# A change to a kernel

A Trainium2 kernel in raw Bass. Each change is traced through the code before it is run; then its result is given, and at the end why.

## The inputs

From the reference program:

~~~python
D_MODEL = 1024
BATCH = 1
SEQ = 512
DEPTH = 2
N_HEADS = 8
Q_LORA = 256
KV_LORA = 128
QK_NOPE = 64
QK_ROPE = 32
QK_DIM = QK_NOPE + QK_ROPE
V_DIM = 64
ATTN_WIDTH = N_HEADS * V_DIM
ROPE_THETA = 10000.0
Q_BLOCK = 128
D_SSM = 512
GROUP_CH = 16
N_GROUPS = D_SSM // GROUP_CH
STATE = 64
DT_MIN = 0.001
DT_MAX = 0.1
D_FF = ((8 * D_MODEL + 3 * 256 - 1) // (3 * 256)) * 256
IN_COLS = Q_LORA + KV_LORA + QK_ROPE + D_SSM + 2 * D_MODEL
EPS = 1e-6
kernel_name = "mla_s5_gated_hybrid_encoder"
_drawn_inputs = setup_inputs
def setup_inputs(seed: int = 0) -> dict:
    key = jax.random.key(seed)
    ks = jax.random.split(key, 32)
    def nrm(k, shape, fan_in):
        return jax.random.normal(k, shape, jnp.float32) * (fan_in ** -0.5)
    def gain(k, shape):
        return 1.0 + 0.02 * jax.random.normal(k, shape, jnp.float32)
    L = DEPTH
    n_idx = jnp.arange(STATE, dtype=jnp.float32)
    lam_re = -0.5 + 0.01 * jax.random.normal(ks[15], (L, 2, N_GROUPS, STATE), jnp.float32)
    lam_im = math.pi * n_idx + 0.01 * jax.random.normal(ks[16], (L, 2, N_GROUPS, STATE), jnp.float32)
    log_dt = jax.random.uniform(ks[17], (L, 2, N_GROUPS), jnp.float32,
                                minval=math.log(DT_MIN), maxval=math.log(DT_MAX))
    return {
        "x": jax.random.normal(ks[0], (BATCH, SEQ, D_MODEL), jnp.float32),
        "norm1_g": gain(ks[1], (L, D_MODEL)),
        "w_in": nrm(ks[2], (L, D_MODEL, IN_COLS), D_MODEL),
        "q_lat_g": gain(ks[3], (L, Q_LORA)),
        "w_uq": nrm(ks[4], (L, Q_LORA, N_HEADS * QK_DIM), Q_LORA),
        "kv_lat_g": gain(ks[5], (L, KV_LORA)),
        "w_uk": nrm(ks[6], (L, KV_LORA, N_HEADS * QK_NOPE), KV_LORA),
        "w_uv": nrm(ks[7], (L, KV_LORA, N_HEADS * V_DIM), KV_LORA),
        "q_norm_g": gain(ks[8], (L, QK_DIM)),
        "k_norm_g": gain(ks[9], (L, QK_DIM)),
        "w_attn_up": nrm(ks[10], (L, ATTN_WIDTH, D_MODEL), ATTN_WIDTH),
        "ssm_lam_re": lam_re,
        "ssm_lam_im": lam_im,
        "ssm_log_dt": log_dt,
        "ssm_b_re": nrm(ks[11], (L, 2, N_GROUPS, STATE, GROUP_CH), 2 * GROUP_CH),
        "ssm_b_im": nrm(ks[12], (L, 2, N_GROUPS, STATE, GROUP_CH), 2 * GROUP_CH),
        "ssm_c_re": nrm(ks[13], (L, 2, N_GROUPS, GROUP_CH, STATE), 2 * STATE),
        "ssm_c_im": nrm(ks[14], (L, 2, N_GROUPS, GROUP_CH, STATE), 2 * STATE),
        "ssm_d": jax.random.normal(ks[18], (L, D_SSM), jnp.float32),
        "w_glu": nrm(ks[19], (L, D_SSM, 2 * D_MODEL), D_SSM),
        "w_o": nrm(ks[20], (L, D_MODEL, D_MODEL), D_MODEL),
        "norm2_g": gain(ks[21], (L, D_MODEL)),
        "w_ffn_gate": nrm(ks[22], (L, D_MODEL, D_FF), D_MODEL),
        "w_ffn_up": nrm(ks[23], (L, D_MODEL, D_FF), D_MODEL),
        "w_ffn_down": nrm(ks[24], (L, D_FF, D_MODEL), D_FF),
    }
def setup_inputs(seed=0):
    import zlib
    import numpy as np
    out = dict(_drawn_inputs(seed))
    spreads = {}
    factors = {'norm1_g': 7.756,
     'q_lat_g': 8.0,
     'kv_lat_g': 8.0,
     'q_norm_g': 8.0,
     'k_norm_g': 8.0,
     'ssm_lam_re': 8.0,
     'ssm_b_re': 3.269,
     'ssm_b_im': 3.287,
     'ssm_c_re': 3.261,
     'ssm_c_im': 3.247,
     'norm2_g': 2.679}
    for name, (base, spread) in spreads.items():
        noise = np.random.default_rng([zlib.crc32(name.encode()), seed]).standard_normal(out[name].shape)
        drawn = base * np.exp(spread * noise) if base else spread * noise
        out[name] = jnp.asarray(drawn.astype(out[name].dtype))
    for name, factor in factors.items():
        out[name] = (out[name] * factor).astype(out[name].dtype)
    return out
~~~

## The kernel

This version passes the check below. Parts that the changes do not touch are left out, as marked.

~~~python
from contextlib import ExitStack
import numpy as np
import concourse.bass as bass
from concourse import mybir
ALU = mybir.AluOpType
ACT = mybir.ActivationFunctionType
AX = mybir.AxisListType
F32 = mybir.dt.float32
F32R = mybir.dt.float32r
P = 128
D_MODEL, SEQ, DEPTH = 1024, 512, 2
HEADS, QK, NOPE, ROPE, VD = 8, 96, 64, 32, 64
Q_LORA, KV_LORA = 256, 128
D_SSM, GCH, STATE = 512, 16, 64
D_FF = ((8 * D_MODEL + 3 * 256 - 1) // (3 * 256)) * 256
EPS = 1e-6
THETA = 10000.0
KT = D_MODEL // P
TT = SEQ // P
QC, LC = Q_LORA // P, (Q_LORA + KV_LORA) // P
LAT = Q_LORA + KV_LORA + ROPE
HALF = ROPE // 2
PAIRS = HEADS // 2
UNITS = 2 * TT
FB = D_FF // P
CHUNK = P // GCH
NCH = SEQ // CHUNK
BLOCKS = D_SSM // P
BG = P // GCH
PG = BG // 2
C8 = PG * 2
NPW = CHUNK + 1
KW = (2 * CHUNK - 1) * GCH
HC = D_MODEL // 2
S_U, S_LAT, S_GATE, S_ATT, S_UP, S_GLU, S_WO, S_FFN, S_DOWN = 0, 4, 8, 24, 28, 32, 40, 48, 92
SLABS = 116
RING = 4
STAGES = 2
AHEAD = 3
DOWN_SLABS = 12
C32 = BLOCKS * C8
PAR = 3 * C32 + 2 * C32 * GCH
DEEP = 3
QKV = 2 * (QK + NOPE + VD)
QKC = 2 * (QK + NOPE)
GCOLS = 2 * KT + LC
SM_SCALE = 1.0 / float(np.sqrt(QK))
MAGIC = 12582912.0
TWO_PI = 2 * np.pi
PI_A, PI_B = 6.28125, 0.00193500518798828125
PI_C = TWO_PI - PI_A - PI_B
PI_IN = 3.1415925
def build(nc, xT, stream, gcols, gqk, grows, dskip, params, cmat, rope, ident_in, out):
    with ExitStack() as ctx:
        def sem(name):
            return ctx.enter_context(nc.semaphore(name))
        def sb(name, shape, dt=F32):
            return ctx.enter_context(nc.sbuf_tensor(name, shape, dt))
        X = sb("X", [P, KT, SEQ])
# ... lines 60 to 71 left out
        SS = sb("SS", [P, SEQ])
        RS = sb("RS", [P, SEQ])
# ... lines 74 to 81 left out
        KD = sb("KD", [GCH, BG * GCH])
        KR = sb("KR", [P, TT, ROPE])
# ... lines 84 to 87 left out
        ARENA = 109 * 1024
        ctx.enter_context(nc.sbuf_tensor("arena", [P, ARENA // 4 + 8], F32))
        class Region:
            def __init__(self, at):
                self.at = at
            def take(self, name, shape, dt=F32):
                size = int(np.prod(shape[1:])) * 4
                size = (size + 31) // 32 * 32
                assert self.at + size <= ARENA, (name, self.at, size)
                t = nc.alloc_sbuf_tensor_at(name, shape, dt, offset=arena_at + self.at)
                self.at += size
                return t
        XGB = KT * SEQ * 4 * 2
# ... lines 101 to 114 left out
        LZ = r.take("LZ", [P, TT, LAT])
        U = r.take("U", [P, BG, NCH])
        Call = r.take("Call", [P, BLOCKS, 2, C8 * GCH])
        rot = r.take("rot", [P, 3, C32])
        pwc = r.take("pwc", [P, 2, C32, NPW])
        pwi = r.take("pwi", [P, 2, C32, CHUNK])
        BB = r.take("BB", [P, 2, C32, GCH])
        BBb = r.take("BBb", [P, 2, C8, GCH])
        tmpp = r.take("tmpp", [P, 2, C8 // 2, P])
        BPI = r.take("BPI", [P, 2, C8, P])
        work_at = r.at
        work = r.take("work", [P, 2, C8 * NPW * GCH])
        in_at = r.at
        InT = r.take("InT", [P, 2, C8, P])
        CP = r.take("CP", [P, 2, C8, NPW * GCH])
        TR = r.take("TR", [P, 2, C8, NCH])
        decay = r.take("decay", [P, C8, NCH])
        S = r.take("S", [P, 2, C8, NCH])
        Toep = r.take("Toep", [P, BG, P])
        Kf = Region(work_at).take("Kf", [GCH, BG, KW])
        r2 = Region(in_at)
        RV = r2.take("RV", [P, 2, C8 * NCH])
        RT = r2.take("RT", [P, 2, C8 * NCH])
        Yb = Region(in_at).take("Yb", [NCH, CHUNK, P])
        Yt = SS
        r2 = Region(in_at)
        par = r2.take("par", [P, PAR])
        small = r2.take("small", [P, 26, C32])
        pwr = r2.take("pwr", [P, 2, C32, NPW])
        uT = Region(r.at - BG * P * 4).take("uT", [P, CHUNK, NCH])
        r = Region(XGB)
        qks = r.take("qks", [P, TT, 5 * VD])
# ... lines 147 to 149 left out
        QW = r.take("QW", [P, TT, 2, QK])
        KW_ = r.take("KW_", [P, TT, 2, QK])
# ... lines 152 to 162 left out
        r = Region(XGB)
        yT = r.take("yT", [P, BLOCKS, CHUNK, NCH])
        gel = r.take("gel", [P, 2, SEQ])
        gyh = r.take("gyh", [P, BLOCKS, SEQ], F32R)
# ... lines 167 to 175 left out
        u_scr = nc.dram_tensor("u_scr", [BLOCKS, CHUNK, P, NCH], F32).ap()
        y_scr = nc.dram_tensor("y_scr", [BLOCKS, P, SEQ], F32).ap()
        ps = ctx.enter_context(nc.psum_tensor("ps", [P, 8, SEQ], F32))
# ... lines 179 to 209 left out
        trig_ready = sem("trig_ready")
        bpi_ready = sem("bpi_ready")
        cp_ready = sem("cp_ready")
        inT_ps = sem("inT_ps")
        inT_ready = sem("inT_ready")
        k_ps = sem("k_ps")
# ... lines 216 to 265 left out
        TURN = ((0, 0), (2, 1), (1, 6), (3, 7))
# ... lines 267 to 282 left out
        def _(pool):
# ... lines 284 to 286 left out
            def remainder(n, s):
                pool.wait_ge(wh_ready, n + 1)
                pool.wait_ge(slab_done, n + 1)
                pool.tensor_tensor(wl[:, s, :], stage[:, s % STAGES, :], wh[:, s, :].bitcast(F32),
                                   ALU.subtract).then_inc(wl_ready, 1)
            with pool.Fori(0, DEPTH) as l:
                for n in range(S_GATE):
                    remainder(SLABS * l + n, n % RING)
                def s5(b, more):
                    for j in range(4):
                        remainder(SLABS * l + S_GATE + 4 * b + j, j)
                        if more and j in (1, 2):
                            half = j - 1
                            if half == 0:
                                pool.wait_ge(inT_ps, BLOCKS * l + b + 2)
                                pool.sem_inc(pool_entered, 1)
                            c0 = C8 // 2 * half
                            sh = [P, C8 // 2, CHUNK, GCH]
                            cols = bass.ds(C8 * (b + 1) + c0, C8 // 2)
                            o = [BPI[:, r, c0:c0 + C8 // 2, :].rearrange("p c (s g) -> p c s g", g=GCH)
                                 for r in range(2)]
                            w = [pwi[:, r, cols, :][:, :, :, None].broadcast_to(sh) for r in range(2)]
                            a = [BB[:, r, cols, :][:, :, None, :].broadcast_to(sh) for r in range(2)]
                            t = [tmpp[:, r].rearrange("p c (s g) -> p c s g", g=GCH) for r in range(2)]
                            pool.tensor_tensor(o[0], a[0], w[0], ALU.mult)
# ... lines 312 to 315 left out
                            pool.tensor_tensor(o[0], o[0], t[0], ALU.subtract)
                            pool.tensor_tensor(o[1], o[1], t[1], ALU.add).then_inc(bpi_ready, 1)
                            pool.drain()
                with pool.Fori(0, BLOCKS - 1) as b:
# ... lines 320 to 323 left out
                def normed(n):
                    pool.wait_ge(qk_inv, n + 1)
                    pool.sem_inc(pool_entered, 1)
                    r2 = [ast[:, c, :].rearrange("p (t h) -> p t h", h=2) for c in range(2)]
                    pool.tensor_tensor(QW[:], qkv[:, :, 0:2 * QK].rearrange("p t (h q) -> p t h q", h=2),
                       r2[0][:, :, :, None].broadcast_to([P, TT, 2, QK]), ALU.mult)
                    pool.tensor_tensor(KW_[:, :, :, 0:NOPE], qkv[:, :, 2 * QK:QKC].rearrange("p t (h q) -> p t h q", h=2),
                       r2[1][:, :, :, None].broadcast_to([P, TT, 2, NOPE]), ALU.mult)
                    pool.tensor_tensor(KW_[:, :, :, NOPE:QK], KR[:, :, None, :].broadcast_to([P, TT, 2, ROPE]),
                       r2[1][:, :, :, None].broadcast_to([P, TT, 2, ROPE]), ALU.mult)
                    pool.drain()
                def rotated():
                    q1, q2 = QW[:, :, :, NOPE:NOPE + HALF], QW[:, :, :, NOPE + HALF:QK]
                    cs = [ctab[:, c, :, None, :].broadcast_to([P, TT, 2, HALF]) for c in range(4)]
                    for o, a, w in ((0, q1, cs[0]), (1, q2, cs[1]), (2, q2, cs[2]), (3, q1, cs[3])):
                        pool.tensor_tensor(rt[:, o], a, w, ALU.mult)
                    pool.drain()
                    pool.tensor_tensor(q1, rt[:, 0], rt[:, 1], ALU.subtract)
                    pool.tensor_tensor(q2, rt[:, 2], rt[:, 3], ALU.add)
                    pool.drain().then_inc(qk_ready, 1)
                def v_rest(n):
                    pool.wait_ge(vh_ready, n + 1)
                    pool.tensor_tensor(vl[:], qkv[:, :, QKC:QKV], vh[:].bitcast(F32), ALU.subtract).then_inc(v_ready, 1)
# ... lines 347 to 357 left out
        def _(act):
            def copy(o, i, **kw):
                return act.activation(o, i, ACT.Copy, **kw)
            def split(l, n, j):
                act.wait_ge(staged[j % STAGES], 16 * (SLABS // STAGES * l + 1) + 8 * (n - j % STAGES))
                act.wait_ge(slab_done, SLABS * l + n + 1)
                copy(wh[:, j, :], stage[:, j % STAGES, :]).then_inc(wh_ready, 1)
# ... lines 365 to 369 left out
            with act.Fori(0, DEPTH) as l:
# ... lines 371 to 388 left out
                act.activation(small[:, 7, :], small[:, 1, :], ACT.Exp)
                act.activation(rot[:, 0, :], small[:, 1, :], ACT.Exp, scale=float(CHUNK))
                act.activation(small[:, 9, :], small[:, 3, :], ACT.Sin)
                act.activation(rot[:, 1, :], small[:, 4, :], ACT.Sin)
# ... lines 393 to 411 left out
                def squares_of_latents():
                    act.drain()
                    for t in range(TT):
                        act.activation(lsq[:, t, 0:Q_LORA], LZ[:, t, 0:Q_LORA], ACT.Square, accum_out=lst[:, 0, t:t + 1])
                        act.activation(lsq[:, t, Q_LORA:LC * P], LZ[:, t, Q_LORA:LC * P], ACT.Square,
                                       accum_out=lst[:, 1, t:t + 1])
                        act.activation(lsq[:, t, LC * P:LAT], LZ[:, t, LC * P:LAT], ACT.Square,
                                       accum_out=kss[:, t:t + 1])
                    act.drain()
                    act.activation(lst[:, 0, :], lst[:, 0, :], ACT.Sqrt, bias=eps[:], scale=1.0 / Q_LORA)
                    act.activation(lst[:, 1, :], lst[:, 1, :], ACT.Sqrt, bias=eps[:], scale=1.0 / KV_LORA).then_inc(lat_rms, 1)
                act.wait_ge(u_sent, 64 * l + 64)
                def s5(b, first=False):
                    act.dma_start(U[:].rearrange("p g k -> p (g k)"),
                                  u_scr[b].rearrange("s (c g) k -> (s c) (g k)", g=BG)).then_inc(u_loaded, 16)
                    act.wait_ge(inT_ps, BLOCKS * l + b + 2)
                    for c in range(2):
                        for h in range(2):
# ... lines 430 to 432 left out
                    for j in range(4):
                        split(l, S_GATE + AHEAD + 4 * b + j, (AHEAD + j) % RING)
                        if j == 1:
# ... lines 436 to 441 left out
                            act.wait_ge(k_ready, BLOCKS * l + b + 1)
                            for s in range(CHUNK):
                                at = (CHUNK - 1 - s) * GCH
                                act.dma_start(Toep[s * GCH:(s + 1) * GCH, :, :], Kf[:, :, at:at + P])\
                                   .then_inc(toep_loaded, 16)
                        if j == 3:
                            act.wait_ge(y_done, BLOCKS * l + b + 2)
                            for gi in range(2):
                                last = copy(Yb[:].rearrange("k s (g c) -> k g s c", c=GCH)[:, gi::2, :, :],
                                            ps[0:NCH, 2 + gi, :].rearrange("k (g s c) -> k g s c", s=CHUNK, c=GCH))
                            last.then_inc(y_copied, 1)
                        if j == 3 and first:
# ... lines 454 to 469 left out
                def raw(n, t):
                    act.wait_ge(qkv_ps, TT * n + t + 1)
                    copy(qkv[:, t, :], ps[:, 6 + t % 2, 0:QKV]).then_inc(qkv_copied, 1)
                def squares(n):
                    act.wait_ge(qkv_copied, TT * n + TT)
                    act.activation(qks[:], qkv[:, :, 0:QKC], ACT.Square).then_inc(qk_sq, 1)
                def root(n):
                    act.wait_ge(qk_ss, n + 1)
                    act.activation(ast[:], ast[:], ACT.Sqrt, bias=eps[:], scale=1.0 / QK).then_inc(qk_rms, 1)
                def turned(n):
                    for i, (c, bank) in enumerate(TURN):
                        act.wait_ge(qkT_ps, 4 * n + i + 1)
                        copy(qkTh[:, c, :], ps[0:QK, bank, :], scale=gcol2[:, c // 2:c // 2 + 1]).then_inc(qkTh_ready, 1)
# ... lines 483 to 503 left out
                                 ps[:, 2 + v % 2, :].rearrange("p (t q) -> p t q", q=P)).then_inc(pTh_ready, 1)
                        if not last:
                            if u == TT:
                                squares(n + 1)
                            if u == 1 + TT:
                                root(n + 1)
                        elif u in (1, 3, 5):
                            split(l, S_UP + u // 2, u // 2)
                    if not last:
                        turned(n + 1)
                    act.wait_ge(pv_done, 4 * n + 4)
                    copy(oTh[0:VD, hp, :], ps[0:VD, 4, :])
                    copy(oTh[VD:P, hp, :], ps[VD:P, 5, :]).then_inc(oh_ready, 1)
                    if not last:
                        copy(vh[:], qkv[:, :, QKC:QKV]).then_inc(vh_ready, 1)
                for t in range(TT):
                    raw(PAIRS * l, t)
                squares(PAIRS * l)
                copy(vh[:], qkv[:, :, QKC:QKV]).then_inc(vh_ready, 1)
                root(PAIRS * l)
                turned(PAIRS * l)
                with act.Fori(0, PAIRS - 1) as hp:
                    units(hp, False)
                units(PAIRS - 1, True)
                act.wait_ge(o_ready, PAIRS * l + PAIRS + 1)
                act.wait_ge(y_sent, 16 * (BLOCKS * l + BLOCKS + 1))
                act.dma_start(yT[:].rearrange("p b s k -> p b (s k)"),
                              y_scr.rearrange("b p n -> p b n")).then_inc(y_loaded, 16)
                for j in range(4):
                    split(l, S_UP + AHEAD + j, (AHEAD + j) % RING)
                    if j == 0:
                        act.wait_ge(y_loaded, 16 * l + 16)
                    if j >= 2:
                        act.wait_ge(gy_ready, BLOCKS * l + j - 1)
                    act.activation(gel[:, j % 2, :].rearrange("p (k s) -> p s k", s=CHUNK), yT[:, j, :, :],
                                   ACT.Gelu_apprx_tanh).then_inc(gelu_ready, 1)
                with act.Fori(0, KT // 4) as i:
                    for j in range(4):
                        m = 4 * i + j
                        split(l, S_GLU + AHEAD + m, (AHEAD + j) % RING)
                        act.wait_ge(slab_done, RING + SLABS * l + S_GLU + 1 + m)
                        act.wait_ge(mix_ready, KT * l + m + 1)
                        act.activation(sig[:, j % 2, :], ps[:, 5 + 2 * (j % 2), :], ACT.Sigmoid).then_inc(sig_ready, 1)
                with act.Fori(0, KT // 4) as i:
                    for j in range(4):
                        m = 4 * i + j
                        split(l, S_WO + AHEAD + m, (AHEAD + j) % RING)
                        act.wait_ge(xm_ready, KT * l + m + 5)
                        act.wait_ge(x2_ready, KT * l + m + 1)
                        copy(xg2h[:, m, :], X[:, m, :], scale=gcol[:, bass.ds(m + KT, 1)])
                        act.activation(sq[:, j % 2, :], X[:, m, :], ACT.Square).then_inc(x2h_ready, 1)
                act.wait_ge(stat_ready, 2 * l + 2)
                act.activation(RS[:], ps[:, 0, :], ACT.Sqrt, bias=eps[:], scale=1.0 / D_MODEL).then_inc(rms_ready, 1)
                with act.Fori(0, FB // 2) as i:
                    for j in range(4):
                        split(l, S_FFN + AHEAD + 4 * i + j, (AHEAD + j) % RING)
                        if j % 2:
                            b = j // 2
                            act.wait_ge(gn_ready, FB * l + 2 * i + (b + 1))
                            act.activation(act1[:, b, :], act1[:, b, :], ACT.Silu).then_inc(silu_ready, 1)
                            act.wait_ge(hid_ready, FB * l + 2 * i + (b + 1))
                            copy(hidh[:, 2 * i + b, :], hid[:, b, :]).then_inc(hidh_ready, 1)
                with act.Fori(0, 5) as i:
                    for j in range(4):
                        split(l, S_DOWN + AHEAD + 4 * i + j, (AHEAD + j) % RING)
                split(l, SLABS - 1, RING - 1)
        @block.vector
        def _(dve):
            tt, ts, stt, cp = dve.tensor_tensor, dve.tensor_scalar, dve.scalar_tensor_tensor, dve.tensor_copy
            MUL, ADD, SUB = ALU.mult, ALU.add, ALU.subtract
            def complex_product(o, a, b, t):
                tt(o[0], a[0], b[0], MUL)
                tt(o[1], a[0], b[1], MUL)
                tt(t[0], a[1], b[1], MUL)
                tt(t[1], a[1], b[0], MUL)
                dve.drain()
                tt(o[0], o[0], t[0], SUB)
                return tt(o[1], o[1], t[1], ADD)
            for s, n in ((gate_free, 2), (o_ready, 1), (up_free, 4), (mix_ready, 2), (xm_ready, 4), (x2_ready, 2), (ffn_free, 2)):
                dve.sem_inc(s, n)
            dve.wait_ge(x_loaded, 16 * KT)
            dve.sem_inc(x_ready, KT)
            with dve.Fori(0, DEPTH) as l:
                for k in range(KT):
                    dve.wait_ge(xh_ready, KT * l + k + 1)
                    stt(xgl[:, k, :], X[:, k, :], gcol[:, k:k + 1], xgh[:, k, :].bitcast(F32), MUL, SUB)
                    if k == 0:
                        cp(SS[:], sq[:, 0, :]).then_inc(xg_ready, 1)
                    else:
                        tt(SS[:], SS[:], sq[:, k % 2, :], ADD).then_inc(xg_ready, 1)
                    dve.drain()
                f = lambda i, n=1: small[:, i, :] if n == 1 else small[:, i:i + n, :]
                lre, lim = par[:, 0:C32], par[:, C32:2 * C32]
                Bv = par[:, 3 * C32:PAR].rearrange("p (r c g) -> p r c g", r=2, c=C32)
                dve.wait_ge(dt_ready, l + 1)
                tt(f(1), lre, f(0), MUL)
                tt(f(13), lim, f(0), MUL)
                dve.drain()
                ts(f(14), f(13), float(CHUNK), None, MUL)
                dve.drain()
                ts(f(15, 2), f(13, 2), 1.0 / TWO_PI, MAGIC, MUL, ADD)
                dve.drain()
                ts(f(15, 2), f(15, 2), MAGIC, None, SUB)
                dve.drain()
                for c in (PI_A, PI_B, PI_C):
                    stt(f(13, 2), f(15, 2), -c, f(13, 2), MUL, ADD)
                    dve.drain()
                ts(f(3, 2), f(13, 2), PI_IN, -PI_IN, ALU.min, ALU.max)
                dve.drain()
                ts(f(5, 2), f(3, 2), -1.0, None, MUL)
                dve.drain()
                tt(f(5, 2), f(5, 2), f(3, 2), ALU.min)
                dve.drain()
                ts(f(5, 2), f(5, 2), TWO_PI / 4, None, ADD).then_inc(ang_ready, 1)
                dve.wait_ge(rms_ready, 2 * l + 1)
                dve.reciprocal(RS[:], RS[:]).then_inc(rs_ready, 1)
                dve.drain()
                def turns(b, tmp):
                    cols = bass.ds(C8 * b, C8)
                    cp(TR[:, 0, :, 0], rot[:, 2, cols])
                    cp(TR[:, 1, :, 0], rot[:, 1, cols])
                    cp(decay[:], rot[:, 0, cols][:, :, None].broadcast_to([P, C8, NCH]))
                    dve.drain()
                    dve.memset(decay[:, :, 0], 0.0)
                    m = 1
                    while m < NCH:
                        w = [TR[:, r, :, m - 1:m].broadcast_to([P, C8, m]) for r in range(2)]
                        a = [TR[:, r, :, 0:m] for r in range(2)]
                        o = [TR[:, r, :, m:2 * m] for r in range(2)]
                        t = [tmp[:, r, 0:C8 * m].rearrange("p (c m) -> p c m", m=m) for r in range(2)]
                        complex_product(o, a, w, t)
                        dve.drain()
                        m *= 2
                def matrices(b):
                    cols = bass.ds(C8 * b, C8)
                    dve.wait_ge(toep_loaded, 128 * (BLOCKS * l + b + 1))
                    sh = [P, C8, NPW, GCH]
                    o = [CP[:, r].rearrange("p c (s g) -> p c s g", g=GCH) for r in range(2)]
                    w = [pwc[:, r, cols, :][:, :, :, None].broadcast_to(sh) for r in range(2)]
                    a = [Call[:, bass.ds(b, 1), r, :].rearrange("p o (c g) -> p (o c) g", g=GCH)[:, :, None, :]
                         .broadcast_to(sh) for r in range(2)]
                    t = [work[:, r, :].rearrange("p (c s g) -> p c s g", s=NPW, g=GCH) for r in range(2)]
                    tt(t[0], a[1], w[1], MUL)
                    tt(t[1], a[1], w[0], MUL)
                    dve.wait_ge(y_done, BLOCKS * l + b + 1)
                    tt(o[0], a[0], w[0], MUL)
                    tt(o[1], a[0], w[1], MUL)
                    cp(BBb[:], BB[:, :, cols, :])
                    dve.drain()
                    c0, c1 = (CP[:, r].rearrange("p c q -> p (c q)") for r in range(2))
                    tt(c0, c0, work[:, 0, :], SUB)
                    stt(c1, c1, -1.0, work[:, 1, :], MUL, SUB).then_inc(cp_ready, 1)
                for j in range(4):
                    dve.wait_ge(slab_done, RING + SLABS * l + S_U + j + 1)
                    if j:
                        dve.wait_ge(u_sent, 64 * l + 16 * j)
                    tt(uT[:].rearrange("p s k -> p k s"), ps[:, j, :].rearrange("p (k s) -> p k s", s=CHUNK),
                       RS[:].rearrange("p (k s) -> p k s", s=CHUNK), MUL).then_inc(u_taken, 1)
                    if j == 1:
                        dve.wait_ge(rcol_ps, l + 1)
                        cp(rscol[:], ps[:, 5, 0::P]).then_inc(rcol_ready, 1)
                        dve.wait_ge(trig_ready, l + 1)
                        tt(f(17), f(7), f(11), MUL)
                        tt(f(18), f(7), f(9), MUL)
                        tt(f(20), lre, lre, MUL)
                        tt(f(21), lim, lim, MUL)
                        dve.drain()
                        ts(f(19), f(17), 1.0, None, SUB)
                        tt(f(20), f(20), f(21), ADD)
                        dve.drain()
                        dve.reciprocal(f(20), f(20))
                        tt(f(22), f(19), lre, MUL)
                        tt(f(23), f(18), lim, MUL)
                        tt(f(24), f(18), lre, MUL)
                        tt(f(25), f(19), lim, MUL)
                        dve.drain()
                        tt(f(22), f(22), f(23), ADD)
                        tt(f(24), f(24), f(25), SUB)
                        dve.memset(pwr[:, 0, :, 0], 1.0)
                        dve.memset(pwr[:, 1, :, 0], 0.0)
                        cp(pwr[:, :, :, 1], f(17, 2))
                        dve.drain()
                        tt(f(22), f(22), f(20), MUL)
                        tt(f(24), f(24), f(20), MUL)
                        for m in (1, 2, 4):
                            w = [pwr[:, r, :, m:m + 1].broadcast_to([P, C32, m]) for r in range(2)]
                            a = [pwr[:, r, :, 1:m + 1] for r in range(2)]
                            o = [pwr[:, r, :, m + 1:2 * m + 1] for r in range(2)]
                            t = [work[:, r, 0:C32 * m].rearrange("p (c m) -> p c m", m=m) for r in range(2)]
                            complex_product(o, a, w, t)
                            dve.drain()
                        w = [f(22 + 2 * r)[:, :, None].broadcast_to([P, C32, GCH]) for r in range(2)]
                        t = [work[:, r, 0:C32 * GCH].rearrange("p (c g) -> p c g", g=GCH) for r in range(2)]
                        complex_product([BB[:, 0], BB[:, 1]], [Bv[:, 0], Bv[:, 1]], w, t)
                        for r in range(2):
                            cp(pwi[:, r, 0::2, :], pwr[:, r, 0::2, CHUNK - 1::-1])
                            cp(pwi[:, r, 1::2, :], pwr[:, r, 1::2, 0:CHUNK])
                            cp(pwc[:, r, 0::2, :], pwr[:, r, 0::2, :])
                            last = cp(pwc[:, r, 1::2, :], pwr[:, r, 1::2, ::-1])
                        dve.drain()
                        sh = [P, C8, CHUNK, GCH]
                        dve.wait_ge(inT_ps, BLOCKS * l + 1)
                        complex_product([BPI[:, r].rearrange("p c (s g) -> p c s g", g=GCH) for r in range(2)],
                                        [BB[:, r, 0:C8, None, :].broadcast_to(sh) for r in range(2)],
                                        [pwi[:, r, 0:C8, :, None].broadcast_to(sh) for r in range(2)],
                                        [work[:, r, 0:C8 * P].rearrange("p (c s g) -> p c s g", s=CHUNK, g=GCH)
                                         for r in range(2)]).then_inc(bpi_ready, 2)
                turns(0, work)
                matrices(0)
                def gate(b, j):
                    dve.wait_ge(slab_done, RING + SLABS * l + S_GATE + 4 * b + (j + 1))
                    tt(gates[:, 4 * b + j, :], ps[:, j % 2, :], RS[:], MUL).then_inc(gate_free, 1)
                def latents():
                    dve.wait_ge(lat_rms, l + 1)
                    dve.reciprocal(lst[:], lst[:])
                    kr = LZ[:, :, LC * P:LAT]
                    tt(kr, kr, grow[:, 1:2, :].broadcast_to([P, TT, ROPE]), MUL)
                    dve.drain()
                    for t in range(TT):
                        ts(LZ[:, t, 0:Q_LORA], LZ[:, t, 0:Q_LORA], lst[:, 0, t:t + 1], None, MUL)
                        ts(LZ[:, t, Q_LORA:LC * P], LZ[:, t, Q_LORA:LC * P], lst[:, 1, t:t + 1], None, MUL)
                    k1_, k2_ = LZ[:, :, LC * P:LC * P + HALF], LZ[:, :, LC * P + HALF:LAT]
                    cos, sin = csb[:, 0, :, :], csb[:, 1, :, :]
                    for o, a, b in ((0, k1_, cos), (1, k2_, sin), (2, k2_, cos), (3, k1_, sin)):
                        tt(krt[:, o, :, :], a, b, MUL)
                    dve.drain()
                    tt(KR[:, :, 0:HALF], krt[:, 0, :, :], krt[:, 1, :, :], SUB)
                    tt(KR[:, :, HALF:ROPE], krt[:, 2, :, :], krt[:, 3, :, :], ADD)
                    for o, trig, g in ((0, cos, 0), (1, sin, 1), (2, cos, 1), (3, sin, 0)):
                        tt(ctab[:, o, :, :], trig, grow[:, 0:1, g * HALF:(g + 1) * HALF].broadcast_to([P, TT, HALF]), MUL)
                    dve.drain().then_inc(latn_ready, 1)
                def s5(b, more, first=False):
                    gate(b, 0)
                    dve.drain()
                    dve.wait_ge(v_ps, BLOCKS * l + b + 1)
                    T0, T1 = (TR[:, r].rearrange("p c k -> p (c k)") for r in range(2))
                    tt(RV[:, 0, :], ps[:, 2, :], T0, MUL)
                    tt(RV[:, 1, :], ps[:, 3, :], T0, MUL)
                    tt(RT[:, 0, :], ps[:, 3, :], T1, MUL)
                    tt(RT[:, 1, :], ps[:, 2, :], T1, MUL)
                    dve.drain()
                    tt(RV[:, 0, :], RV[:, 0, :], RT[:, 0, :], ADD)
                    tt(RV[:, 1, :], RV[:, 1, :], RT[:, 1, :], SUB)
                    dve.drain()
                    dec = decay[:].rearrange("p c k -> p (c k)")
                    for r in range(2):
                        dve.tensor_tensor_scan(RT[:, r, :], dec, RV[:, r, :], 0.0, MUL, ADD)
                    dve.memset(S[:, :, 0::2, 0], 0.0)
                    dve.memset(S[:, :, 1::2, NCH - 1], 0.0)
                    dve.drain()
                    tt(RV[:, 0, :], RT[:, 0, :], T0, MUL)
                    tt(RV[:, 1, :], RT[:, 1, :], T0, MUL)
                    dve.drain()
                    tt(RT[:, 0, :], RT[:, 0, :], T1, MUL)
                    tt(RT[:, 1, :], RT[:, 1, :], T1, MUL)
                    dve.drain()
                    for r, op in ((0, SUB), (1, ADD)):
                        a, b_ = (w.rearrange("p (c k) -> p c k", k=NCH) for w in (RV[:, r, :], RT[:, 1 - r, :]))
                        tt(S[:, r, 0::2, 1:NCH], a[:, 0::2, 0:NCH - 1], b_[:, 0::2, 0:NCH - 1], op)
                        last = tt(S[:, r, 1::2, 0:NCH - 1], a[:, 1::2, NCH - 2::-1], b_[:, 1::2, NCH - 2::-1], op)
                    last.then_inc(s_ready, 1)
                    dve.wait_ge(k_copied, BLOCKS * l + b + 1)
                    mid = (CHUNK - 1) * GCH
                    kd = KD[:].rearrange("p (g c) -> p g c", c=GCH)
                    tt(kd, ident[0:GCH, None, 0:GCH].broadcast_to([GCH, BG, GCH]),
                       dsk[:, bass.ds(BG * (BLOCKS * l + b), BG)][:, :, None].broadcast_to([GCH, BG, GCH]), MUL)
                    for gi in range(2):
                        kv = ps[0:GCH, 4 + 2 * gi:6 + 2 * gi, :].rearrange("p b (h c) -> p (b h) c", h=2)
                        tt(Kf[:, gi::2, mid:P], Kf[:, gi::2, mid:P], kv[:, :, 0:GCH], ADD)
                    dve.drain()
                    tt(Kf[:, :, mid:P], Kf[:, :, mid:P], kd, ADD).then_inc(k_ready, 1)
                    if more:
                        turns(b + 1, RT)
                    gate(b, 1)
                    gate(b, 2)
                    if more:
                        matrices(b + 1)
                    if first:
                        latents()
                    gate(b, 3)
                    dve.drain()
                s5(0, True, first=True)
                with dve.Fori(1, BLOCKS - 1) as b:
                    s5(b, True)
                s5(BLOCKS - 1, False)
                dve.wait_ge(latTh_ready, l + 1)
                for c in range(LC):
                    last = stt(latTl[:, c, :], ps[:, 5 + c, :], gcol[:, 2 * KT + c:2 * KT + c + 1],
                               latTh[:, c, :].bitcast(F32), MUL, SUB)
                last.then_inc(latT_ready, 1)
                def sums(n):
                    dve.wait_ge(qk_sq, n + 1)
                    dve.tensor_reduce(ast[:, 0, :], qks[:, :, 0:2 * QK].rearrange("p t (h q) -> p t h q", h=2),
                                      AX.X, ADD)
                    dve.tensor_reduce(ast[:, 1, :], qks[:, :, 2 * QK:QKC].rearrange("p t (h q) -> p t h q", h=2),
                                      AX.X, ADD)
                    dve.drain()
                    k2 = ast[:, 1, :].rearrange("p (t h) -> p t h", h=2)
                    tt(k2, k2, kss[:, :, None].broadcast_to([P, TT, 2]), ADD).then_inc(qk_ss, 1)
                def inverse(n):
                    dve.wait_ge(qk_rms, n + 1)
                    dve.reciprocal(ast[:], ast[:]).then_inc(qk_inv, 1)
                def turned(n):
                    for i, (c, bank) in enumerate(TURN):
                        dve.wait_ge(qkTh_ready, 4 * n + (i + 1))
                        stt(qkTl[:, c, :], ps[0:QK, bank, :], gcol2[:, c // 2:c // 2 + 1],
                            qkTh[:, c, :].bitcast(F32), MUL, SUB).then_inc(qkT_ready, 1)
                def output(hp):
                    dve.wait_ge(oh_ready, PAIRS * l + hp + 1)
                    tt(oTl[0:VD, hp, :], ps[0:VD, 4, :], oTh[0:VD, hp, :].bitcast(F32), SUB)
                    tt(oTl[VD:P, hp, :], ps[VD:P, 5, :], oTh[VD:P, hp, :].bitcast(F32), SUB).then_inc(o_ready, 1)
                def units(hp, first=False, last=False):
                    n = PAIRS * l + hp
                    for u in range(UNITS + 2):
                        at = UNITS * n + u
                        if u < UNITS:
                            e = u % DEEP
                            dve.wait_ge(score_ps, at + 1)
                            dve.reduce_max(mxs[:, e:e + 1], ps[:, u % 2, :], AX.X)
                            dve.drain()
                            ts(nmx[:, e:e + 1], mxs[:, e:e + 1], -SM_SCALE, None, MUL).then_inc(max_ready, 1)
                        if 1 <= u <= UNITS:
                            e = (u - 1) % DEEP
                            dve.wait_ge(exp_ready, at)
                            dve.reciprocal(prc[:, e:e + 1], psm[:, e:e + 1])
                            dve.drain()
                            ts(prob[:, e, :], prob[:, e, :], prc[:, e:e + 1], None, MUL).then_inc(prob_ready, 1)
                        if u == 1 and not first:
                            output(hp - 1)
                        if u >= 2:
                            v = u - 2
                            o = (slice(None), v // 2 % 2, slice(None), slice(v % 2 * P, (v % 2 + 1) * P))
                            dve.wait_ge(pTh_ready, at - 1)
                            tt(pTl[o], ps[:, 2 + v % 2, :].rearrange("p (t q) -> p t q", q=P),
                               pTh[o].bitcast(F32), SUB).then_inc(pT_ready, 1)
                        if not last:
                            if u == 1 + TT:
                                sums(n + 1)
                            if u == 2 + TT:
                                inverse(n + 1)
                    if not last:
                        turned(n + 1)
                sums(PAIRS * l)
                inverse(PAIRS * l)
                turned(PAIRS * l)
                units(0, first=True)
                with dve.Fori(1, PAIRS - 1) as hp:
                    units(hp)
                units(PAIRS - 1, last=True)
                output(PAIRS - 1)
                dve.wait_ge(gate_done, 2 * KT * l + 2 * KT)
                for j in range(4):
                    dve.wait_ge(slab_done, RING + SLABS * l + S_UP + j + 1)
                    for c in range(2):
                        m = 2 * j + c
                        tt(gates[:, m, :], gates[:, m, :], ps[:, 2 * (j % 2) + c, :], MUL).then_inc(up_free, 1)
                    dve.wait_ge(gelu_ready, BLOCKS * l + j + 1)
                    cp(gyh[:, j, :], gel[:, j % 2, :])
                    dve.drain()
                    tt(gyl[:, j, :], gel[:, j % 2, :], gyh[:, j, :].bitcast(F32), SUB).then_inc(gy_ready, 1)
                with dve.Fori(0, KT // 4) as i:
                    for j in range(4):
                        m = 4 * i + j
                        mx = mix[:, j % 2, :]
                        dve.drain()
                        dve.wait_ge(sig_ready, KT * l + m + 1)
                        tt(mx, ps[:, 4 + 2 * (j % 2), :], sig[:, j % 2, :], MUL)
                        dve.drain()
                        tt(mx, mx, gates[:, KT + m, :], MUL)
                        dve.drain()
                        tt(mx, mx, gates[:, m, :], ADD)
                        dve.drain()
                        cp(mixh[:, m, :], mx)
                        dve.drain()
                        tt(mixl[:, m, :], mx, mixh[:, m, :].bitcast(F32), SUB).then_inc(mix_ready, 1)
                dve.memset(SS[:], 0.0)
                with dve.Fori(0, KT // 4) as i:
                    for j in range(4):
                        m = 4 * i + j
                        dve.wait_ge(slab_done, RING + SLABS * l + S_WO + 1 + m)
                        tt(X[:, m, :], X[:, m, :], ps[:, j, :], ADD).then_inc(xm_ready, 1)
                        dve.drain()
                        dve.wait_ge(x2h_ready, KT * l + m + 1)
                        stt(xg2l[:, m, :], X[:, m, :], gcol[:, bass.ds(m + KT, 1)], xg2h[:, m, :].bitcast(F32), MUL, SUB)
                        tt(SS[:], SS[:], sq[:, j % 2, :], ADD).then_inc(x2_ready, 1)
                dve.wait_ge(rms_ready, 2 * l + 2)
                dve.reciprocal(RS[:], RS[:]).then_inc(rs_ready, 1)
                dve.drain()
                with dve.Fori(0, FB // 2) as i:
                    for b in range(2):
                        at = FB * l + 2 * i + (b + 1)
                        dve.wait_ge(slab_done, RING + SLABS * l + S_FFN + 4 * i + (2 * b + 1))
                        tt(act1[:, b, :], ps[:, 4 + 2 * b, :], RS[:], MUL).then_inc(gn_ready, 1)
                        dve.wait_ge(slab_done, RING + SLABS * l + S_FFN + 4 * i + (2 * b + 2))
                        tt(act2[:], ps[:, 5 + 2 * b, :], RS[:], MUL).then_inc(ffn_free, 1)
                        dve.drain()
                        dve.wait_ge(silu_ready, at)
                        tt(hid[:, b, :], act1[:, b, :], act2[:], MUL).then_inc(hid_ready, 1)
                        dve.drain()
                        dve.wait_ge(hidh_ready, at)
                        tt(hidl[:, 2 * i + b, :], hid[:, b, :], hidh[:, 2 * i + b, :].bitcast(F32), SUB)\
                            .then_inc(hidl_ready, 1)
                for h in range(2):
                    dve.wait_ge(slab_done, RING + SLABS * l + S_DOWN + DOWN_SLABS * (h + 1))
                    for c in range(KT // 2):
                        m = KT // 2 * h + c
                        tt(X[:, m, :], X[:, m, :], ps[:, m, :], ADD).then_inc(x_ready, 1)
                dve.drain()
        @block.tensor
        def _(pe):
            def products(o, wt, x, start, stop):
                pe.matmul(o, wt[0], x[0], start=start, stop=False)
                pe.matmul(o, wt[0], x[1], start=False, stop=False)
                return pe.matmul(o, wt[1], x[0], start=False, stop=stop)
            def weight(s, a, n):
                return wh[:, s, a:a + n], wl[:, s, a:a + n]
            def enter():
                pe.sem_inc(entered, 1)
            pe.sem_inc(slab_done, RING)
            pe.sem_inc(y_done, 1)
            pe.sem_inc(inT_ps, 1)
            pe.wait_ge(const_loaded, 48)
            pe.wait_ge(const_set, 1)
            with pe.Fori(0, DEPTH) as l:
                def ready(n):
                    pe.wait_ge(wl_ready, SLABS * l + n + 1)
# ... lines 930 to 957 left out
                with pe.Fori(0, BLOCKS) as b:
                    nb = BLOCKS * l + b + 1
                    def gate(j):
                        ready(S_GATE + 4 * b + j)
                        pe.wait_ge(gate_free, 2 * KT * l + 4 * b + (j + 1))
                        for k in range(KT):
                            last = products(ps[:, j % 2, :], weight(j, k * P, P), (xgh[:, k, :], xgl[:, k, :]),
                                            k == 0, k == KT - 1)
                        last.then_inc(slab_done, 1)
                    pe.wait_ge(bpi_ready, 2 * nb)
                    for r in range(2):
                        for c in range(C8):
                            last = pe.transpose(ps[:, 4 + 2 * r + c // 4, (c % 4) * P:(c % 4 + 1) * P],
                                                BPI[:, r, c, :], ident[:])
                    last.then_inc(inT_ps, 1)
                    gate(0)
                    pe.wait_ge(inT_ready, nb)
# ... lines 975 to 1017 left out
                    enter()
                    for s in range(CHUNK):
                        last = pe.transpose(ps[:, 2, s * NCH:(s + 1) * NCH], Yb[:, s, :], ident[0:NCH, 0:NCH])
                    last.then_inc(yt_ps, 1)
# ... lines 1022 to 1046 left out
                def turn(n):
                    pe.wait_ge(qk_ready, n + 1)
                    pe.sem_inc(slab_done, 1)
                    for c, bank in TURN:
                        for t in range(TT):
                            last = pe.transpose(ps[0:QK, bank, t * P:(t + 1) * P], (QW, KW_)[c // 2][:, t, c % 2, :],
                                                ident[:])
                        last.then_inc(qkT_ps, 1)
# ... lines 1055 to 1154 left out
def lay_out(x, norm1_g, w_in, q_lat_g, w_uq, kv_lat_g, w_uk, w_uv, q_norm_g, k_norm_g,
            w_attn_up, ssm_lam_re, ssm_lam_im, ssm_log_dt, ssm_b_re, ssm_b_im, ssm_c_re,
            ssm_c_im, ssm_d, w_glu, w_o, norm2_g, w_ffn_gate, w_ffn_up, w_ffn_down):
    L = DEPTH
    def cols(w, n):
        _, k, m = w.shape
        return w.reshape(L, k // P, P, m // n, n).transpose(0, 3, 2, 1, 4)
    stream = np.zeros((L, SLABS, P, 1024), np.float32)
    def put(at, n, parts, col=0):
        parts = parts.reshape(L, n, P, -1)
        stream[:, at:at + n, :, col:col + parts.shape[-1]] = parts
# ... lines 1166 to 1183 left out
    def column(g):
        return g.reshape(L, -1, P).transpose(0, 2, 1)
    gcols = np.concatenate([column(g) for g in (norm1_g, norm2_g, q_lat_g, kv_lat_g)], -1)
    rows = np.stack([q_norm_g, k_norm_g], 1)
    grows = np.broadcast_to(rows[:, :, NOPE:].reshape(L, 1, 2 * ROPE), (L, P, 2 * ROPE))
    gqk = np.concatenate([rows[:, :, :NOPE], np.ones((L, 2, ROPE), np.float32)], -1).transpose(0, 2, 1)
    dskip = ssm_d.reshape(L, BLOCKS, BG, GCH).transpose(3, 0, 1, 2).reshape(GCH, -1)
    def state(a):
        a = a.reshape((L, 2, BLOCKS, PG, 2, STATE, -1))
        return a.transpose(0, 4, 5, 2, 3, 1, 6).reshape(L, P, BLOCKS, -1)
    dt = np.broadcast_to(ssm_log_dt[..., None], ssm_log_dt.shape + (STATE,))
    params = np.concatenate([state(a).reshape(L, P, -1) for a in (
        ssm_lam_re, ssm_lam_im, dt, ssm_b_re, ssm_b_im)], -1)
    cmat = np.concatenate([state(c.transpose(0, 1, 2, 4, 3)) for c in (ssm_c_re, ssm_c_im)], -1).reshape(L, P, -1)
    inv_freq = (1.0 / (np.float32(THETA) ** (np.arange(0, ROPE, 2, dtype=np.float32) / ROPE))).astype(np.float32)
    ang = np.arange(SEQ, dtype=np.float32)[:, None] * inv_freq[None, :]
    rope = np.stack([np.cos(ang), np.sin(ang)]).astype(np.float32)
    rope = rope.reshape(2, TT, P, HALF).transpose(2, 0, 1, 3).reshape(P, -1)
# ... lines 1202 to 1205 left out
def kernel(**inputs):
    import concourse.bacc as bacc
    from concourse.bass_utils import run_bass_kernel_spmd
    data = lay_out(**{k: np.asarray(v) for k, v in inputs.items()})
    nc = bacc.Bacc("TRN2", target_bir_lowering=False, num_devices=1)
    arrays, args = {}, []
    for name, a in data.items():
        a = np.ascontiguousarray(a)
        arrays[f"in_{name}"] = a
        args.append(nc.dram_tensor(f"in_{name}", a.shape, mybir.dt.from_np(a.dtype), kind="ExternalInput").ap())
    args.append(nc.dram_tensor("out_x", (KT, P, SEQ), F32, kind="ExternalOutput").ap())
# ... lines 1217 to 1220 left out
~~~

## The check

Each version is built for the chip and then run in the instruction-level simulator with its race detector on. The run must end, and the outputs must be finite and agree with the reference within bounds. A version can fail by a data race, a semaphore race, a deadlock, NaN or inf, wrong values, a read of memory that it has not written, or a refusal by the build. The simulator fills memory that was never written with NaN and refuses most reads of bytes that still belong to an earlier tile.

## Change 1, to the kernel above

~~~diff
--- before.py
+++ after.py
@@ -701,13 +701,14 @@
                             cp(pwc[:, r, 0::2, :], pwr[:, r, 0::2, :])
                             last = cp(pwc[:, r, 1::2, :], pwr[:, r, 1::2, ::-1])
                         dve.drain()
-                        sh = [P, C8, CHUNK, GCH]
-                        dve.wait_ge(inT_ps, BLOCKS * l + 1)
-                        complex_product([BPI[:, r].rearrange("p c (s g) -> p c s g", g=GCH) for r in range(2)],
-                                        [BB[:, r, 0:C8, None, :].broadcast_to(sh) for r in range(2)],
-                                        [pwi[:, r, 0:C8, :, None].broadcast_to(sh) for r in range(2)],
-                                        [work[:, r, 0:C8 * P].rearrange("p (c s g) -> p c s g", s=CHUNK, g=GCH)
-                                         for r in range(2)]).then_inc(bpi_ready, 2)
+                    sh = [P, C8, CHUNK, GCH]
+                    dve.wait_ge(inT_ps, BLOCKS * l + 1)
+                    complex_product([BPI[:, r].rearrange("p c (s g) -> p c s g", g=GCH) for r in range(2)],
+                                    [BB[:, r, 0:C8, None, :].broadcast_to(sh) for r in range(2)],
+                                    [pwi[:, r, 0:C8, :, None].broadcast_to(sh) for r in range(2)],
+                                    [work[:, r, 0:C8 * P].rearrange("p (c s g) -> p c s g", s=CHUNK, g=GCH)
+                                     for r in range(2)]).then_inc(bpi_ready, 2)
+                dve.drain()
                 turns(0, work)
                 matrices(0)
                 def gate(b, j):
~~~

### Trace

1. The diff has one hunk, in the vector block's loop `for j in range(4)` over the U slabs.
 - The lines from `sh = [P, C8, CHUNK, GCH]` to `.then_inc(bpi_ready, 2)` move from 24 to 20 spaces, out of `if j == 1:` but still inside `for j`.
 - A `dve.drain()` at 16 spaces comes after the loop, before `turns(0, work)`.
 - Buffers touched: BPI, BB, pwi, work. Semaphores: inT_ps (wait) and bpi_ready (increment). No shape or bank is altered.

2. Loop membership. The loop body's first line, `dve.wait_ge(slab_done, RING + SLABS * l + S_U + j + 1)`, has 20 spaces, and `if j == 1:` has 20 as well. The moved statements therefore belong to the loop body. They run for j = 0, 1, 2 and 3, where before they ran for j = 1 only. Each trip adds 2 to bpi_ready, so a layer's prologue adds 8 in place of 2.

3. Waits at l = 0, j = 0. The first wait is slab_done >= 4 + 0 + 0 + 0 + 1 = 5. PE starts with `pe.sem_inc(slab_done, RING)`, which is 4, and its first U slab should supply the fifth. `if j:` is false and `if j == 1:` is false. After the `uT` write comes `dve.wait_ge(inT_ps, BLOCKS * l + 1)`, which asks for 1. PE's `pe.sem_inc(inT_ps, 1)` at the start supplies it. Nothing holds DVE back here, so the product is issued on the first trip.

4. Operands at l = 0, j = 0: who has written them? `complex_product` starts with `tt(o[0], a[0], b[0], MUL)`, where a[0] is `BB[:, 0, 0:C8, None, :]` and b[0] is `pwi[:, 0, 0:C8, :, None]`.
 - The writer of BB is `complex_product([BB[:, 0], BB[:, 1]], ...)`, inside `if j == 1:`.
 - The writers of pwi are `cp(pwi[:, r, 0::2, :], ...)` and `cp(pwi[:, r, 1::2, :], ...)`, also inside `if j == 1:`.
 Both come one trip later on the same engine. No other printed line writes either name; Pool's `s5` only reads them.

5. Could another tile's bytes lie there, already written? After XGB = 8·512·4·2 = 32768 bytes, the same region takes LZ (6656 bytes), U (2048), Call (4096), rot (384), pwc (2304), pwi (2048) and BB (4096), in that order, after the unprinted lines 101 to 114. The overlays printed for this phase start at `work_at` or `in_at` (Kf, RV, RT, Yb, par, small, pwr) or at `r.at - BG * P * 4` (uT). All of those lie above BB. par's DMA lands at in_at, past work, so it does not cover BB or pwi. The attention and GLU overlays at `Region(XGB)` can share these addresses, but in layer 0 they are written only later. Lines 101 to 114 are unseen; by the printed lines, pwi and BB hold the NaN fill at this read.

6. Do later trips hide it? At j = 1 the real BB and pwi are formed and `dve.drain()` stands before the product, so that trip reads good values. Trips j = 2 and 3 repeat the same product into BPI. The final BPI content for block 0 would be finite, so the output alone might look right. The bad read at j = 0 nevertheless happens on every schedule, and NaN is written into work and BPI on the way.

7. Semaphore counts. PE waits `pe.wait_ge(bpi_ready, 2 * nb)`, with nb = 1, 2, 3, 4 in layer 0: 2, 4, 6, 8. In the old code DVE gave 2 for block 0, and Pool gave 2 each for blocks 1, 2 and 3, one per half. Now DVE alone gives 8 in the prologue. The wait for block 0 is met by the j = 0 product, and the waits for blocks 1 to 3 (4, 6, 8) are met by DVE's j = 1, 2 and 3 rather than by Pool's `then_inc(bpi_ready, 1)`.

8. Does that let PE read BPI while another engine writes it? For nb = 2 the wait for 4 no longer asks for Pool's halves, so by itself it would let PE run `pe.transpose(..., BPI[:, r, c, :], ident[:])` against Pool's `pool.tensor_tensor(o[0], a[0], w[0], ALU.mult)` into the same BPI. Pool entered that region on inT_ps >= 2, which PE's first transposes raise. Lines 975 to 1017 could hold other waits, but no printed one links Pool's products to these transposes apart from bpi_ready. So a wait met by foreign increments is possible in block 1, and a data race only if no left-out wait orders the two engines.

9. Block 0 has a similar exposure: bpi_ready = 2 after j = 0, while DVE still rewrites BPI at j = 1 to 3. Lines 930 to 957 hold PE's U and latent matmuls and whatever waits keep it back, so the gap cannot be sized. PE could reach the transposes only after the U slabs.

10. Neighbours on DVE. At j = 1 the power recurrences write `work` after the j = 0 product read it. The last two instructions of that product read `work` as t, and the later writes follow in queue order with drains between. The new `dve.drain()` before `turns(0, work)` orders the final product before `work` is reused, so that addition closes its own place. The moved wait on inT_ps keeps its value, BLOCKS * l + 1, for all four trips. In layer 1 it asks for 5, met by 1 + 4 increments of layer 0, so nothing hangs there.

11. Legality. Operands, engine and memory are the same as in the j = 1 form: DVE `tensor_tensor` on SBUF with broadcast steps. No space changes.

12. Weighing. The unwritten read of BB and pwi on the first trip of layer 0 is certain on every schedule, and it comes before PE can reach any BPI transpose. The early passing of bpi_ready and the resulting races in blocks 0 and 1 come later. The NaN is a consequence of the same read. The forecast is failure by a read of memory never written, with a NaN report as the nearest alternative name.

Verdict before the run: it reads memory that it has not written, or goes out of bounds (chance of passing: 2 in 100).

### Result

The version read memory that it had not written, or went out of bounds.

~~~text
RuntimeError: Attempt to read data for sbuf tensor BB_64 (id: 49) accessed memory that's uninitialized
~~~

## Trying a fix

Step 4 found this fault: `BB_64` (id 49) is `BB`, read by the moved product at l = 0, j = 0. Step 7's surplus, 8 increments for 2, shares the cause. The product must run once, after the loop; the added drain stays behind it.

~~~diff
--- before.py
+++ after.py
@@ -702,11 +702,11 @@
                             last = cp(pwc[:, r, 1::2, :], pwr[:, r, 1::2, ::-1])
                         dve.drain()
-                    sh = [P, C8, CHUNK, GCH]
-                    dve.wait_ge(inT_ps, BLOCKS * l + 1)
-                    complex_product([BPI[:, r].rearrange("p c (s g) -> p c s g", g=GCH) for r in range(2)],
-                                    [BB[:, r, 0:C8, None, :].broadcast_to(sh) for r in range(2)],
-                                    [pwi[:, r, 0:C8, :, None].broadcast_to(sh) for r in range(2)],
-                                    [work[:, r, 0:C8 * P].rearrange("p (c s g) -> p c s g", s=CHUNK, g=GCH)
-                                     for r in range(2)]).then_inc(bpi_ready, 2)
+                sh = [P, C8, CHUNK, GCH]
+                dve.wait_ge(inT_ps, BLOCKS * l + 1)
+                complex_product([BPI[:, r].rearrange("p c (s g) -> p c s g", g=GCH) for r in range(2)],
+                                [BB[:, r, 0:C8, None, :].broadcast_to(sh) for r in range(2)],
+                                [pwi[:, r, 0:C8, :, None].broadcast_to(sh) for r in range(2)],
+                                [work[:, r, 0:C8 * P].rearrange("p (c s g) -> p c s g", s=CHUNK, g=GCH)
+                                 for r in range(2)]).then_inc(bpi_ready, 2)
                 dve.drain()
                 turns(0, work)
~~~

The product now follows the `j == 1` writes of `BB` and `pwi` and their drain, and `bpi_ready` again gains 2 per layer from DVE. The new risk is a deadlock, since the increment now follows the U waits of j = 2 and 3. Their `slab_done` targets need only U slabs, which likely precede PE's `bpi_ready` wait in the left-out lines, and `u_sent` likely rests on `u_taken` alone. The last drain still guards `work`, so a pass is likely. Chance of passing: 93 in 100.

The patched version passed the check.

The run confirms that the patched order passes the check, with no deadlock from the later increment; the patched version was not run on a chip. The patch cures the fault and adds no wait. It gives up the product's place inside the loop. The forecast's remarks on `slab_done` and `u_sent` guess at left-out lines, and a pass does not prove them.

## Why change 1 failed

The simulator's rule decides: a DVE `tensor_tensor` read of bytes that nothing has written is refused, even if a later trip would overwrite the result. Before the change, the `if j == 1:` branch protected the product: it stood after the writers and a drain.

On a chip the j = 0 values would be stale, and later trips recompute them. The harm is the count: in block 0 `pe.wait_ge(bpi_ready, 2 * nb)` asks for 2, which the j = 0 product already meets before DVE rewrites `BPI` in the later trips, so the transposes may read `BPI` unfinished (not run).

The trace in hindsight. Steps 2 to 5 decided it. The sizes in step 5 recount correctly: 6656, 2048, 4096, 384, 2304, 2048 and 4096 bytes.

Step 6 is false in "NaN is written into work and BPI on the way": the message shows the read itself refused, so that product wrote nothing. Step 12's "The NaN is a consequence of the same read" repeats that error. Step 12 also goes too far in "the resulting races in blocks 0 and 1": it states as certain what steps 8 and 9 leave open.

The result settles step 5's doubt about lines 101 to 114 for `BB`: no earlier write had covered all of the bytes read. It does not settle it for `pwi`, which the message does not name. Steps 8 and 9 lean on left-out PE lines and were not reached by the failing run. Step 8 also does not weigh `ready`: its wait on wl_ready, which Pool raises for a block's fourth gate slab only after both halves, could order the two engines, but the later `gate` calls are in the left-out lines. The count in steps 2 and 7, 2 per trip for 8, is right, and the patched version, which adds 2 once per layer, does not have that fault.

To carry over. When statements are moved out of a branch that only one trip takes, such as `if j == 1:`, but stay in the loop, check the trips before it for operands that only the branch writes, and multiply each semaphore increment by the new trip count against its waits.
